# A change to a kernel

A Trainium2 kernel in raw Bass. Each change is traced through the code before it is run; then its result is given, and at the end why.

## The inputs

From the reference program:

~~~python
D_MODEL = 1024
BATCH = 1
SEQ = 512
DEPTH = 1
MEM_LEN = 256
CONV_W = 512
CONV_WIDTH = 3
ATT_HEADS = 8
ATT_DH = 64
ATT_W = ATT_HEADS * ATT_DH
MOBA_BLOCK = 256
MOBA_TOPK = 3
Q_CHUNK = 16
MEM_HEADS = 4
MEM_DH = 128
MEM_W = MEM_HEADS * MEM_DH
NUM_BUCKETS = 32
MAX_EXACT = NUM_BUCKETS // 2
MAX_DISTANCE = 1024
D_FF = 2816
FFN_CONV_WIDTH = 3
N_BRANCHES = 3
RMS_EPS = 1e-6
NEG = -1e30
IN_SPLITS = [CONV_W, CONV_W, CONV_W, ATT_W, ATT_W, ATT_W, MEM_W, D_MODEL, D_MODEL, D_MODEL]
IN_COLS = sum(IN_SPLITS)
IN_OFFSETS = list(np.cumsum(IN_SPLITS)[:-1])
HG_HEADS = 4
HG_DK = 128
HG_DV = 128
HG_WIDTH = HG_HEADS * HG_DV
SA_HEADS = 4
SA_DH = 64
SA_WIDTH = SA_HEADS * SA_DH
MEM_DH_2 = 64
MEM_WIDTH = MEM_HEADS * MEM_DH_2
MIX_WIDTH = HG_WIDTH + SA_WIDTH + MEM_WIDTH
IDX_HEADS = 8
IDX_DH = 64
TOPK_MAX = 256
N_MEM = 256
D_FF_2 = -(-8 * D_MODEL // (3 * 256)) * 256
CHUNK = 64
Q_BLOCK = 128
EPS = 1e-6
IN_WIDTH = sum(IN_SIZES)
f32 = jnp.float32
def setup_inputs(seed=0):
    out = dict(first_inputs(seed))
    for name, value in second_inputs(seed + 1).items():
        if name != "x":
            out[name + "_2"] = value
    return out
def setup_inputs(seed=0):
    import zlib
    import numpy as np
    out = dict(_drawn_inputs(seed))
    spreads = {}
    factors = {'g_mem': 7.573,
     'b_gate': 8.0,
     'ffn_conv_b': 5.857,
     'norm_mix_2': 6.531,
     'norm_mem_2': 41.967,
     'norm_ffn_2': 16.492,
     'hg_out_gain_2': 21.643,
     'sa_q_gain_2': 141.559,
     'sa_k_gain_2': 97.483,
     'mem_q_gain_2': 37.76,
     'mem_k_gain_2': 46.289}
    for name, (base, spread) in spreads.items():
        noise = np.random.default_rng([zlib.crc32(name.encode()), seed]).standard_normal(out[name].shape)
        drawn = base * np.exp(spread * noise) if base else spread * noise
        out[name] = __import__('jax').numpy.asarray(drawn.astype(out[name].dtype))
    for name, factor in factors.items():
        out[name] = (out[name] * factor).astype(out[name].dtype)
    return out
~~~

## The kernel

This version passes the check below. Parts that the changes do not touch are left out, as marked.

~~~python
import math
from contextlib import ExitStack
import numpy as np
import concourse.bass as bass
from concourse import mybir
F32 = mybir.dt.float32
F32R = mybir.dt.float32r
U8 = mybir.dt.uint8
ACT = mybir.ActivationFunctionType
ALU = mybir.AluOpType
AX = mybir.AxisListType
P = 128
# ... lines 13 to 18 left out
SLOT = 2048
COLS = SLOT // KT
DFF = 2816
FT = DFF // P
HEADS, DH = 8, 64
MHEADS, MDH = 4, 128
NB, NB_EXACT, NB_DIST = 32, 16, 1024
HG, HDK = 4, 128
SAH = 4
# ... lines 28 to 33 left out
VEC = {}
# ... lines 35 to 42 left out
LOADS = [("mem_kv", 4), ("qm", 2), ("v", 2), ("q", 2), ("k", 2), ("cc", 2), ("cv", 2), ("cb", 2),
         ("branch", 18), ("w_out", 4), ("mem_k2", 1), ("up", 22), ("down", 12), ("mem_v2", 1),
         ("iq", 2), ("idx", 1),
         ("hf", 2), ("hq", 2), ("sq", 1), ("sk", 1), ("mq", 1), ("sv", 1), ("hi", 2), ("hg", 2),
         ("w_out_2", 4), ("up_2", 22), ("down_2", 12)]
FIRST = {}
_at = 0
for _name, _n in LOADS:
    FIRST[_name] = _at
    _at += _n
NLOADS = _at
# ... lines 54 to 61 left out
TAIL = 18
NORM_HG = TAIL + 10
NLP = 4
PIECES = (0, 2, 4, KT)
LAG = 3
MEM_PRODUCTS = [72 * s // (MHEADS * TT + LAG + 1) for s in range(MHEADS * TT + LAG + 2)]
# ... lines 68 to 73 stand in the diff
CONV_AHEAD, CONV_BEHIND = 5, 4
CONV_PRODUCTS = [CONV_AHEAD + (12 * KT - CONV_AHEAD - CONV_BEHIND) * s // (HEADS * TT + LAG)
                 for s in range(HEADS * TT + LAG + 1)] + [12 * KT]
CONV_TILE = [min(s for s in range(len(CONV_PRODUCTS)) if CONV_PRODUCTS[s] >= KT * (t + 1)) for t in range(12)]
CONV_STEPS = CONV_TILE[1:10:2]
LOWS = [("mem", KT), ("x", KT), ("turn_mem", 4), ("turn_att", 4), ("conv", 4), ("merged", KT), ("mem_k2", KT),
# ... lines 80 to 90 left out
PLACE, PREVIOUS = [], []
for _m in range(NLOADS):
    _alternate = [_n for _n in range(_m) if _n not in OWN_PLACE]
    if _m in OWN_PLACE:
        PLACE.append(OWN_PLACE[_m][0])
        PREVIOUS.append(OWN_PLACE[_m][1])
    else:
        PLACE.append(len(_alternate) % 2)
        PREVIOUS.append(_alternate[-2] if len(_alternate) > 1 else None)
class Slot:
    def __init__(self, bank, before, ready, load, per=0, ready_per=0):
        self.bank, self.before, self.ready, self.load = bank, before, ready, load
        self.per, self.ready_per = per, ready_per
def plan_banks():
    used, told = [0] * 8, [0] * 8
    slot = {}
    def use(key, bank, load=None):
        if load is None:
            told[bank] += 1
        slot[key] = Slot(bank, used[bank], told[bank] if load is None else load + 1, load)
        used[bank] += 1
    def tiles(name, n, banks=(0, 1, 2, 3), first=None, per=1):
        for t in range(n):
            last = first is not None and t % per == per - 1
            use((name, t), banks[t % len(banks)], first + t // per if last else None)
# ... lines 116 to 118 left out
    def loop(name, banks, times, ends, loads):
        own = [b for c, b in enumerate(banks) if c not in ends]
        for c, b in enumerate(banks):
            if c in ends:
                slot[name, c] = Slot(b, used[b] + banks[:c].count(b), ends[c] + 1, ends[c], banks.count(b), loads)
            else:
                earlier = [x for e, x in enumerate(banks[:c]) if e not in ends].count(b)
# ... lines 126 to 143 left out
    tiles("mem_k", 4, first=0, per=2)
    use(("spread", "mem"), 6)
    tiles("mem_v", 4, (4, 5, 7, 6), first=2, per=2)
    tiles("qm", 4, first=FIRST["qm"], per=2)
# ... lines 148 to 150 left out
    tiles("v", 8, (2, 3), first=FIRST["v"], per=4)
# ... lines 152 to 155 left out
    tiles("k", 4, first=FIRST["k"], per=2)
    attention("att", HEADS * TT)
    tiles("cc", 4, (2, 3), first=FIRST["cc"], per=2)
    tiles("cv", 4, (2, 3), first=FIRST["cv"], per=2)
    tiles("cb", 4, (2, 3), first=FIRST["cb"], per=2)
    tiles("turn_att", 4)
    loop("branch", [0, 1, 2, 3, 4, 5, 6, 7] * 2, 3,
         {c: FIRST["branch"] + m for m, c in enumerate((1, 3, 7, 9, 11, 15))}, 6)
    tiles("w_out", KT, first=FIRST["w_out"], per=2)
# ... lines 165 to 168 left out
    tiles("up_second", 4, first=FIRST["up"] + 2, per=2)
# ... lines 170 to 172 left out
    tiles("mem_v2", 2, first=FIRST["mem_v2"], per=2)
    together("iq", FIRST["iq"])
    norm("x_2")
    use(("ik", 0), 6, FIRST["idx"])
    use(("iw", 0), 1)
    for w in range(len(IDX)):
        use(("idx", w), 4 + w % 4)
    tiles("turn_km", 2, (2, 3))
    tiles("hf", 4, first=FIRST["hf"], per=2)
    tiles("hq", 4, first=FIRST["hq"], per=2)
    for t in range(16):
        use((LEVEL_LOADS[t // 4], t % 4), t % 3, FIRST["sq"] + t // 4 if t % 4 == 3 else None)
# ... lines 185 to 187 left out
    for lv in range(LEVELS):
        tiles(("level", lv), 2, (4 + 2 * (lv % 2), 5 + 2 * (lv % 2)))
    attention("mem_2", 2 * SAH * TT)
    tiles("hi", 8, (2, 3), first=FIRST["hi"], per=4)
    tiles("hg", 8, (2, 3), first=FIRST["hg"], per=4)
# ... lines 193 to 196 left out
    tiles("w_out_2", KT, (4, 5, 0, 1), first=FIRST["w_out_2"], per=2)
# ... lines 198 to 202 left out
class Chain:
    def __init__(self, engine, sem):
        self.engine, self.sem, self.n, self.add = engine, sem, 0, 0
    def __call__(self, ins):
        ins.then_inc(self.sem, 1)
        self.n += 1
        self.engine.wait_ge(self.sem, self.n + self.add)
    def enter(self, i, per):
        self.start, self.per, self.add = self.n, per, i * per
    def leave(self, times):
        assert self.n - self.start == self.per, (self.n - self.start, self.per)
        self.n += self.per * (times - 1)
        self.add = 0
def build(nc, A, out):
    slot = plan_banks()
    ctx = ExitStack()
    with ctx:
# ... lines 220 to 226 left out
        raw = [at(f"raw{s}", (48 + 8 * s) * K, [SLOT]) for s in range(2)]
        w_hi = [at(f"w_hi{s}", (64 + 8 * s) * K, [SLOT], F32R) for s in range(2)]
        w_lo = [at(f"w_lo{s}", (80 + 8 * s) * K, [SLOT], F32R) for s in range(2)]
# ... lines 230 to 242 left out
        for s, own_at in enumerate((40, 56, 44, 0)):
            w_hi.append(at(f"w_hi_own{s}", AR + own_at * K, [SLOT], F32R))
            w_lo.append(at(f"w_lo_own{s}", AR + (own_at + 8) * K, [SLOT], F32R))
# ... lines 246 to 272 left out
        part = [at(f"part{s}", AR + (88 + 2 * s) * K, [S]) for s in range(2)]
# ... lines 274 to 317 left out
        row_2 = [at(f"row_2{s}", AR + (72 + 2 * s) * K, [S]) for s in range(NLP)]
        pT_2 = [at(f"pT_2{s}", AR + (46 + 50 * s) * K, [TT, P]) for s in range(2)]
        assert base + AR + 98 * K <= nc.sbuf_usable_end, (base, AR, nc.sbuf_usable_end)
        bank = [ctx.enter_context(nc.psum_tensor(f"bank{b}", [P, 512], F32)) for b in range(8)]
        def sem(name):
            return ctx.enter_context(nc.semaphore(name))
# ... lines 324 to 329 stand in the diff
        lead_in = [sem(f"lead_in{c}") for c in range(3)]
        hi_piece, lo_piece = sem("hi_piece"), sem("lo_piece")
        mem_tok_in, x_tok_in, tok_sums, mean_ready = (sem(x_) for x_ in ("mem_tok_in", "x_tok_in", "tok_sums",
                                                                         "mean_ready"))
        x_in = [sem("x_in0"), sem("x_in1")]
        vec_in, const_in, onehot_in = (sem(x_) for x_ in ("vec_in", "const_in", "onehot_in"))
# ... lines 336 to 376 left out
        def turn(key, i=None):
            return slot[key].before if i is None else slot[key].before + slot[key].per * i
        def completion(key, i=None):
            s_ = slot[key]
            value = s_.ready if i is None else s_.ready + s_.ready_per * i
            return (bank_ready[s_.bank] if s_.load is None else w_used), value
        def scores(w):
            unit, _, _, keys = UNITS[w]
            return slice(w % 2 * M, (w % 2 + 1) * M) if unit == "mem_2" else slice(0, keys)
        def values(w, width):
            return slice(w % 2 * width, (w % 2 + 1) * width) if w >= UNIT0["att"] else slice(0, width)
        def B(key):
            return bank[slot[key].bank]
        @block.sync
# ... lines 391 to 409 stand in the diff
                    sp.wait_ge(neg_max, UNIT0["att"] + 2 * TT * (pair - 1))
                src = A["bias_scratch"]
                for j in range(2):
                    sp.dma_start(toep[pair % 2][:, j, :],
                                 bass.AP(src.tensor, (2 * pair + j) * 1024, [[1, P], [1, 896]])
                                 ).then_inc(toep_in[pair % 2], 16)
            def lead_piece(c):
                piece = slice(PIECES[c], PIECES[c + 1])
                sp.dma_start(lead[:, piece, :, :], A["lead"][:, piece, :, :]).then_inc(lead_in[c], 16)
            def x_half(c):
                half = slice(c * KT // 2, (c + 1) * KT // 2)
                sp.dma_start(x[:, half, :], A["xT"][:, half, :]).then_inc(x_in[c], 16)
            sp.dma_start(vec[:, :], A["vec"]).then_inc(vec_in, 16)
            for c in range(3):
                lead_piece(c)
            load(1)
            load(2)
            sp.dma_start(mem_tok[:, :, :], A["mem_tok"].rearrange("(t p) d -> p t d", p=P)).then_inc(mem_tok_in, 16)
            sp.dma_start(ident[:, :], A["ident"]).then_inc(const_in, 16)
            sp.dma_start(onehot[0:NB + 1, :], A["onehot"]).then_inc(onehot_in, 16)
            sp.dma_start(relb[0:NB, :], A["rel_bias"]).then_inc(onehot_in, 16)
            x_half(0)
            sp.wait_ge(lo_ready, 2)
            load(3)
            x_half(1)
            sp.wait_ge(lo_ready, 3)
            load(4)
            sp.dma_start(x_tok[:, :, :], A["x_tok"].rearrange("(t p) d -> p t d", p=P)).then_inc(x_tok_in, 16)
            stream(5, FIRST["v"] + 2)
            sp.wait_ge(bank_free[slot["bias", 1].bank], turn(("bias", 1)) + 1)
            sp.dma_start(A["bias_scratch"], bias_row[0:HEADS, :]).then_inc(bias_saved, 16)
            sp.wait_ge(bias_saved, 16)
            toeplitz(0)
            toeplitz(1)
            stream(FIRST["v"] + 2, FIRST["cb"])
            toeplitz(2)
            stream(FIRST["cb"], FIRST["branch"])
            toeplitz(3)
            stream(FIRST["branch"], FIRST["w_out"] + 2)
            sp.wait_ge(w_used, FIRST["w_out"])
            sp.dma_start(mem2T[:, :, :], A["mem2T"][:, :, :]).then_inc(mem2_in, 16)
            stream(FIRST["w_out"] + 2, FIRST["down"] + 2)
            sp.wait_ge(w_used, FIRST["down"])
            sp.dma_start(mem2T[:, :, :], A["mem2T"][:, :, :]).then_inc(mem2_in, 16)
            stream(FIRST["down"] + 2, FIRST["idx"] + 1)
# ... lines 455 to 461 stand in the diff
            sp.wait_ge(stored, 16 * KT)
        @block.gpsimd
        def _(pool):
            nc.gpsimd.memset(ones[:, :], 1.0).then_inc(set_up, 1)
            pool.wait_ge(set_up, 1)
# ... lines 467 to 475 left out
            for u_ in (1, 3):
                last = ("O", UNIT0["mem_2"] - u_)
                pool.wait_ge(bank_free[slot[last].bank], turn(last) + 1)
# ... lines 479 to 493 left out
            nc.gpsimd.memset(skT[0][64:P, :, :], 0.0).then_inc(padded, 1)
            pool.wait_ge(padded, 5)
            pool.wait_ge(*completion(("turn_km", 1)))
            nc.gpsimd.memset(kmT[1][0:64, :, :], 0.0).then_inc(padded, 1)
            pool.wait_ge(padded, 6)
# ... lines 499 to 504 stand in the diff
            n = {"sq": 0, "heads": 0, "x": 0}
            def ready(key, i=None):
                act.wait_ge(*completion(key, i))
            def frees(key, ins):
                ins.then_inc(bank_free[slot[key].bank], 1)
            def round_w(m, i=None, per=0):
                if i is None:
                    if m >= NLOADS:
                        return
                    act.wait_ge(raw_full[m % 2], 16 * (m // 2 + m % 2))
                    if PREVIOUS[m] is not None:
                        act.wait_ge(w_used, PREVIOUS[m] + 1)
                else:
# ... lines 518 to 523 stand in the diff
                nc.scalar.activation(square[n["sq"] % 2][:, 0:src.shape[-1]], src, ACT.Square).then_inc(squared, 1)
                n["sq"] += 1
            def root(width, sem_in, value):
                act.wait_ge(sem_in, value)
                nc.scalar.activation(st[:, 1, 0:width], st[:, 0, 0:width], ACT.Sqrt).then_inc(root_ready, 1)
            def norm_root(name, tokens):
                root(tokens // P, bank_free[7], turn(("sum", name)) + 1)
            def raised(hi, src, gain, j):
                nc.scalar.activation(hi, src, ACT.Copy, scale=vcol(gain, j)).then_inc(rounded, 1)
            def keep_rms(name, dst, tokens=S):
                ready(("spread", name))
                frees(("spread", name), nc.scalar.activation(dst[:, 0:tokens], B(("spread", name))[:, 0:tokens],
                                                             ACT.Copy))
            def tokens_out(name, dst, first=0, count=TT):
                for t in range(first, first + count):
                    ready((name, t))
                    frees((name, t), nc.scalar.activation(dst(t), B((name, t))[:, 0:COLS], ACT.Copy,
                                                          scale=st[:, 5, t % TT:t % TT + 1]))
            def turned(name, tiles, dst, scale=1.0):
                for j in tiles:
                    ready((name, j))
                    nc.scalar.activation(dst(j), B((name, j))[:, :], ACT.Copy, scale=scale).then_inc(rounded, 1)
            def attention(kind, count, between=None):
                rb, tb = (row, pT) if kind in ("mem", "att") else (row_2, pT_2)
                for s in range(count + LAG):
                    if s >= LAG:
# ... lines 550 to 554 left out
                        frees(("T", w), nc.scalar.activation(
                            tb[w % 2][:, 0:keys // P, :], B(("T", w))[:, 0:keys].rearrange("p (c t) -> p c t", t=P),
                            ACT.Copy))
                    if s < count:
# ... lines 559 to 569 left out
                        scale = MDH ** -0.5 if kind == "mem" else 1.0
                        if kind == "mem_2":
                            scale = q_root[:, int(unit == "mem_2"), 0, SAH * i + h:SAH * i + h + 1]
                        nc.scalar.activation(rb[w % NLP][:, 0:keys], src, ACT.Exp, bias=mx[:, w % 8, 1:2], scale=scale,
                                             accum_out=mx[:, w % 8, 2:3]).then_inc(exp_ready, 1)
                    if between is not None:
# ... lines 576 to 586 left out
            for c in range(3):
                act.wait_ge(lead_in[c], 16)
                piece = slice(PIECES[c], PIECES[c + 1])
                nc.scalar.activation(w_hi[0][:, :].rearrange("p (k c) -> p k c", k=KT)[:, piece, :], lead[:, piece, 1, :],
                                     ACT.Copy).then_inc(hi_ready if c == 2 else hi_piece, 1)
# ... lines 592 to 599 left out
            for half_ in range(2):
                cut = slice(half_ * SLOT // 2, (half_ + 1) * SLOT // 2)
                nc.scalar.activation(w_hi[1][:, cut], raw[1][:, cut], ACT.Copy).then_inc(hi_ready if half_ else hi_piece, 1)
# ... lines 603 to 618 left out
            for m in range(2):
                for t in (2 * m, 2 * m + 1):
                    ready(("mem_v", t))
                    frees(("mem_v", t), nc.scalar.activation(mv[:, t % 2, m * COLS:(m + 1) * COLS],
                                                             B(("mem_v", t))[:, 0:COLS], ACT.Copy,
                                                             scale=st[:, 5, 8 + t % 2:9 + t % 2]))
# ... lines 625 to 628 left out
            for t in range(2):
                ready(("bias", t))
                frees(("bias", t), nc.scalar.activation(bias_row[0:HEADS, t * 512:(t + 1) * 512],
                                                        B(("bias", t))[0:HEADS, :], ACT.Copy))
# ... lines 633 to 652 left out
            for t in range(4):
                wait_own(("cb", t))
                nc.scalar.activation(br_hi[:, t, :], cy[:, t, :], ACT.Copy).then_inc(rounded, 1)
            def merged_hi(j):
                act.wait_ge(merge_add, 4 + 16 + j + 1)
                nc.scalar.activation(br_hi[:, j, :], merged[:, j, :], ACT.Copy).then_inc(rounded, 1)
# ... lines 659 to 707 left out
            def up_turn(name, it, i=None):
                for m in range(2):
# ... lines 710 to 713 left out
                    for c in (2 * m, 2 * m + 1):
# ... lines 715 to 719 left out
                        nc.scalar.activation(y[c][:, :], tap[c % 2][:, :], ACT.Identity,
                                             bias=vec[:, bass.ds(j + VEC["ffn_conv_b"], 1)],
                                             scale=vec[:, bass.ds(j + (VEC["ffn_conv_w"] + 2 * 2 * FT), 1)]
# ... lines 723 to 727 left out
                for c in range(2):
                    act.wait_ge(prod, 2 * it + (c + 1))
                    nc.scalar.activation(a_hi[:, bass.ds(1024 * it + 512 * c, 512)], y[2 + c][:, :], ACT.Copy
# ... lines 731 to 736 left out
            for g in range(4):
# ... lines 738 to 746 left out
                for j in (2 * g, 2 * g + 1):
                    ready(("down", j % 4), j // 4)
                    squares(B(("down", j % 4))[:, :])
                    frees(("down", j % 4), nc.scalar.activation(down[:, j * S:(j + 1) * S], B(("down", j % 4))[:, :],
                                                                ACT.Copy))
            norm_root("down", S + M)
            round_w(FIRST["idx"])
            act.wait_ge(rms_col, 3)
            def memory_out(key, t, bank_cols, dst, last):
                ready(key)
                ins = nc.scalar.activation(dst[:, t, :], B(key)[:, bank_cols], ACT.Copy,
                                           scale=st[:, 5, 10 + t:11 + t])
                if last:
                    frees(key, ins)
            for t in range(MT):
                memory_out(("mem_k2", 0), t, slice(t * M, (t + 1) * M), km_tok, t == MT - 1)
            for j in range(2):
                next_input("norm_mix_2", j)
            for t in range(MT):
                memory_out(("mem_v2", t), t, slice(0, M), vm, True)
# ... lines 767 to 774 left out
            nc.scalar.activation(iwT[64:64 + IDXH, :], B(("ik", 0))[64:64 + IDXH, :], ACT.Copy).then_inc(iw_rows, 1)
# ... lines 776 to 780 left out
            for t in range(TT):
                ins = nc.scalar.activation(iw[:, t, :], B(("iw", 0))[:, t * IDXH:(t + 1) * IDXH], ACT.Copy,
                                           scale=st[:, 5, 4 + t:5 + t])
            frees(("iw", 0), ins)
            for w, (i, h) in enumerate(IDX):
                ready(("idx", w))
# ... lines 787 to 789 left out
                frees(("idx", w), nc.scalar.activation(relu[w % 2][:, 0:keys], B(("idx", w))[:, 0:keys], ACT.Relu))
            def turned_heads(name, dst, gain):
                for f in range(2):
                    ready((name, f))
                    if name == "turn_sk":
                        nc.scalar.activation(dst[0][0:64, f, :], B((name, f))[0:64, :], ACT.Copy,
                                             scale=vcol(gain, 0)[0:64, :])
                        frees((name, f), nc.scalar.activation(dst[1][64:P, f, :], B((name, f))[64:P, :], ACT.Copy,
                                                              scale=vcol(gain, 0)[64:P, :]))
                        continue
                    frees((name, f), nc.scalar.activation(dst[:, f, :], B((name, f))[:, :], ACT.Copy,
                                                              scale=vcol(gain, 0)))
            round_w(FIRST["hf"] + 1)
            for odd in range(2):
                rows_ = slice(64 * odd, 64 * odd + 64)
                for f in range(2):
                    ready(("turn_km", f))
                    ins = nc.scalar.activation(kmT[odd][rows_, f, :], B(("turn_km", f))[rows_, 0:M], ACT.Copy,
                                               scale=vcol("mem_k_gain", 0)[rows_, :])
# ... lines 809 to 817 left out
            link(nc.scalar.activation(abs_z[:, :], abs_z[:, :], ACT.Exp, scale=-1.0))
# ... lines 819 to 827 left out
            nc.scalar.activation(kk[:, :], sfx[:, :], ACT.Exp, scale=-1.0).then_inc(kk_ready, 1)
            for lv in range(LEVELS):
# ... lines 830 to 838 left out
                nc.scalar.activation(pairs(z[lv % 2])[:, :, 0, :], pairs(sfx)[:, :, 0, :], ACT.Exp, scale=-1.0
# ... lines 840 to 847 left out
                if lv in (0, 3, 5):
                    round_w(FIRST["sq"] + {0: 2, 3: 3, 5: 4}[lv])
                if lv in (1, 3, 5):
                    head_root(TT * SAH)
                if lv == LEVELS - 1:
                    act.wait_ge(suffix_ready, LEVELS)
                    ready(("self", HG - 1))
                    nc.scalar.activation(kk[:, :], sfx[:, :], ACT.Exp, scale=-1.0).then_inc(decayed, 1)
                if lv in (2, 4, 6):
# ... lines 857 to 862 stand in the diff
                if s % 2 == 0 and 2 <= s <= 16:
                    if s == 2:
                        ready((("level", LEVELS - 1), 1))
                    tokens_out("hi", lambda t: v_hg[:, t % 4, t // 4 * COLS:(t // 4 + 1) * COLS], first=s // 2 - 1,
                               count=1)
                if s % 2 == 0 and 18 <= s <= 32:
# ... lines 869 to 873 left out
                    nc.scalar.activation(g_tok[t // TT][:, t % TT, :],
                                         B(("hg", t))[:, 0:COLS], ACT.Copy, scale=half_)
                    if t >= 2:
                        act.wait_ge(gate_done, t - 1)
                    ins = nc.scalar.activation(th[t % 2][:, :], B(("hg", t))[:, 0:COLS], ACT.Tanh, scale=half_)
                    frees(("hg", t), ins)
                if s == 1:
                    act.wait_ge(prefix_ready, LEVELS)
# ... lines 882 to 887 stand in the diff
                    frees(("turn_kd", c), nc.scalar.activation(kT[:, c, :, :], B(("turn_kd", c))[:, :]
                                                               .rearrange("p (h d) -> p h d", d=HDK), ACT.Copy))
                if TAIL + 6 <= s < TAIL + 10:
                    c = s - TAIL - 6
                    ready(("o_hg", c))
                    if c >= 2:
                        act.wait_ge(summed, n["sq"] - 1)
                    nc.scalar.activation(hg_sq[c % 2][:, :], B(("o_hg", c))[:, :], ACT.Square).then_inc(squared, 1)
                    n["sq"] += 1
                    frees(("o_hg", c), nc.scalar.activation(mix[:, c, MIX_HG:MIX_SA], B(("o_hg", c))[:, :], ACT.Copy))
# ... lines 898 to 904 left out
            for m in range(4):
                round_w(FIRST["w_out_2"] + m + 1)
                for j in (2 * m, 2 * m + 1):
                    if j == KT - 1:
                        round_w(FIRST["up_2"] + 1)
                    wait_own(("w_out_2", j))
# ... lines 911 to 915 left out
            def up_2_turn(name, i=None):
                it = 0 if i is None else i + 1
                if i is not None:
# ... lines 919 to 922 left out
                if i is not None:
# ... lines 924 to 926 left out
                for c in range(2):
                    act.wait_ge(prod, FT + 2 * it + (c + 1))
                    nc.scalar.activation(a_hi[:, bass.ds(1024 * it + 512 * c, 512)], y[2 + c][:, :], ACT.Copy
# ... lines 930 to 936 left out
        def _(dve):
# ... lines 938 to 945 left out
            def split_w(m, i=None, per=0):
                if i is None and m >= NLOADS:
                    return
                dve.wait_ge(hi_ready, m + 1 if i is None else m + 1 + per * i)
                nc.vector.tensor_tensor(w_lo[PLACE[m]][:, :], raw[m % 2][:, :], w_hi[PLACE[m]][:, :].bitcast(F32),
                                        ALU.subtract).then_inc(lo_ready, 1)
            def split_part(m, part):
                if part == 0:
                    dve.wait_ge(hi_ready, m + 1)
                cut = slice(part * SLOT // 2, (part + 1) * SLOT // 2)
                ins = nc.vector.tensor_tensor(w_lo[PLACE[m]][:, cut], raw[m % 2][:, cut],
                                              w_hi[PLACE[m]][:, cut].bitcast(F32), ALU.subtract)
                if part == 1:
                    ins.then_inc(lo_ready, 1)
            def add_squares(first, tokens=S, into=None):
                into = ssq if into is None else into
# ... lines 962 to 965 left out
                else:
                    dve.wait_ge(summed, n["sum"])
                    nc.vector.tensor_tensor(into[:, 0:tokens], into[:, 0:tokens], src, ALU.add).then_inc(summed, 1)
                n["sum"] += 1
            def add_two_squares():
                dve.wait_ge(squared, n["sum"] + 2)
                nc.vector.tensor_tensor(ssq[:, :], ssq[:, :], square[(n["sum"] + 1) % 2][:, :], ALU.add
                                        ).then_inc(summed, 2)
                n["sum"] += 2
            def inverse_root(width, spread=False):
# ... lines 976 to 982 left out
                last = nc.vector.scalar_tensor_tensor(out=r, in0=rr, scalar=1.5, in1=r, op0=ALU.add, op1=ALU.mult)
                if spread:
                    n["inv"] += 1
                    last.then_inc(inv_ready, 1)
                    dve.wait_ge(inv_ready, n["inv"])
                else:
                    link(last)
            def norm_scale(name, tokens, keep=None, extra=0):
                width = (tokens + extra) // P
                ready(("sum", name))
                frees(("sum", name), nc.vector.tensor_scalar(st[:, 0, 0:width], B(("sum", name))[:, 0:width],
                                                             1.0 / D, EPS, ALU.mult, ALU.add))
# ... lines 995 to 998 left out
                if keep is not None:
# ... lines 1000 to 1004 left out
            def low_part(lo, src, hi, key=None):
                n["low"] += 1
                dve.wait_ge(rounded, n["low"])
                nc.vector.tensor_tensor(lo, src, hi.bitcast(F32), ALU.subtract).then_inc(split, 1)
                if key is not None:
                    dve.wait_ge(split, n["low"])
                    dve.sem_inc(bank_free[slot[key].bank], 1)
            def low_gained(lo, src, gain, hi, j):
# ... lines 1013 to 1016 left out
            def residual(name, src, gain, next_gain, lows_free):
                spread = B(("spread", name))[:, :]
                def scale(j):
# ... lines 1020 to 1026 left out
                def add(j):
# ... lines 1028 to 1031 left out
                    nc.vector.tensor_tensor(x[:, j, :], x[:, j, :], src(j), ALU.add).then_inc(x_ready, 1)
# ... lines 1033 to 1060 left out
            def attention(kind, count, bias_of, dst, between=None):
                rb = row if kind in ("mem", "att") else row_2
                for s in range(count + LAG + 1):
# ... lines 1064 to 1074 left out
                    elif s < count:
# ... lines 1076 to 1079 left out
                        scale = -1.0
                        if kind == "mem_2":
                            scale = q_root[:, 0, 1, SAH * i + h:SAH * i + h + 1]
                        if UNITS[w][0] == "mem":
                            link(nc.vector.reduce_max(mx[:, w % 8, 0:1], S_, AX.X))
                            scale = -MDH ** -0.5
# ... lines 1086 to 1131 left out
            for c in range(3):
                piece = slice(PIECES[c], PIECES[c + 1])
                if c == 2:
                    dve.wait_ge(hi_ready, 1)
# ... lines 1136 to 1138 left out
                nc.vector.tensor_tensor(tiled(w_lo), lead[:, piece, 1, :], tiled(w_hi).bitcast(F32), ALU.subtract
                                        ).then_inc(lo_ready if c == 2 else lo_piece, 1)
                for j in range(PIECES[c], PIECES[c + 1]):
                    low_gained(mn_lo[:, j, :], lead[:, j, 0, :], "g_mem", mn_hi[:, j, :], j)
            for half_ in range(2):
                if half_:
                    dve.wait_ge(hi_ready, 2)
                else:
                    dve.wait_ge(hi_piece, 3)
                cut = slice(half_ * SLOT // 2, (half_ + 1) * SLOT // 2)
                nc.vector.tensor_tensor(w_lo[1][:, cut], raw[1][:, cut], w_hi[1][:, cut].bitcast(F32), ALU.subtract
                                        ).then_inc(lo_ready if half_ else lo_piece, 1)
# ... lines 1151 to 1196 left out
            def conv_branch(s):
# ... lines 1198 to 1209 left out
                part_, t = divmod(CONV_TILE.index(s), 4)
# ... lines 1211 to 1229 left out
            def merges(i, last=False):
                for half in range(2):
# ... lines 1232 to 1240 left out
                    for t in range(4):
# ... lines 1242 to 1246 left out
                        dve.sem_inc(bank_free[4 + t], 1)
                        dve.wait_ge(merge_add, 4 + 4 * half + t + 8 * i)
                        nc.vector.tensor_tensor(merged[:, 4 * half + t, :], merged[:, 4 * half + t, :],
                                                part[t % 2][:, :], ALU.add).then_inc(merge_add, 1)
# ... lines 1251 to 1279 left out
            def up_turn(name, it, i=None):
                for m in range(2):
# ... lines 1282 to 1288 left out
                    for c in (2 * m, 2 * m + 1):
# ... lines 1290 to 1296 left out
                        nc.vector.scalar_tensor_tensor(
                            out=y[c][:, 2:], in0=tap[c % 2][:, 0:S - 2], scalar=vec[:, bass.ds(2 * it + col, 1)],
                            in1=y[c][:, 2:], op0=ALU.mult, op1=ALU.add).then_inc(conv_done, 1)
# ... lines 1300 to 1315 left out
            for g in range(4):
# ... lines 1317 to 1323 left out
                for c in range(2) if g == 3 else ():
                    split_w(FIRST["iq"] + c)
# ... lines 1326 to 1331 left out
            split_w(FIRST["idx"])
            def head_norm(src, sq, tokens, keep=None):
# ... lines 1334 to 1337 left out
                link(nc.vector.tensor_reduce(st[:, 0, 0:width], heads(sq), AX.X, ALU.add))
                link(nc.vector.tensor_scalar(st[:, 0, 0:width], st[:, 0, 0:width], 1.0 / 64, EPS, ALU.mult, ALU.add))
                dve.sem_inc(heads_ms, 1)
                inverse_root(width)
                if keep is not None:
# ... lines 1343 to 1348 left out
            split_w(FIRST["hf"])
# ... lines 1350 to 1361 left out
            for w, (i, h) in enumerate(IDX):
                keys = P * (i + 1)
                wait_free(("idx", w))
                if w:
                    dve.wait_ge(relu_used, w)
                nc.vector.scalar_tensor_tensor(out=sel[:, i, 0:keys], in0=relu[w % 2][:, 0:keys],
                                               scalar=iw[:, i, h:h + 1], in1=sel[:, i, 0:keys], op0=ALU.mult,
                                               op1=ALU.add).then_inc(relu_used, 1)
            dve.wait_ge(relu_used, len(IDX))
            for i in range(1, TT):
                link(nc.vector.tensor_tensor(sel[:, i, P * i:P * (i + 1)], sel[:, i, P * i:P * (i + 1)], causal[:, :],
                                             ALU.add))
            def top_keys(first, last):
                for r in range(first, last):
# ... lines 1376 to 1382 left out
            for m in range(2):
                if m == 0:
                    split_w(FIRST["hf"] + 1)
# ... lines 1386 to 1388 left out
                split_w(FIRST["hf"] + m + 2)
                top_keys(5 * m, 5 * m + 5)
            for m in range(2):
                if m == 0:
                    dve.wait_ge(log_in, 4)
                    dve.wait_ge(log_ready, 1)
                    link(nc.vector.scalar_tensor_tensor(out=sfx[:, :], in0=lf[:, :], scalar=0.0, in1=abs_z[:, :],
                                                        op0=ALU.max, op1=ALU.add))
# ... lines 1397 to 1401 left out
                split_w(FIRST["hq"] + m + 2)
# ... lines 1403 to 1412 left out
            def keep_level(lv):
                l_, rows = 1 << lv, slice(0, LEVEL_ROWS[lv])
# ... lines 1415 to 1428 left out
            for lv in range(LEVELS):
# ... lines 1430 to 1440 left out
                nc.vector.tensor_tensor(pairs(lf)[:, :, 1, :], pairs(lf)[:, :, 1, :],
                                        pairs(lf)[:, :, 0, half - 1:half].to_broadcast([P, blocks, half]),
                                        ALU.add).then_inc(prefix_ready, 1)
                if lv == 0:
                    for h in range(HG):
                        keep(h, LEVELS, ("self", h))
                    for h in range(HG):
                        wait_free(("self", h))
                else:
# ... lines 1450 to 1465 stand in the diff
                        link(nc.vector.tensor_copy(
                            e_last[:, :, :], lf[:, :].rearrange("p (h c t) -> p h c t", h=HG, t=P)[:, :, :, P - 1]))
                    cut = slice((s - 4) * S, (s - 2) * S)
                    link(nc.vector.tensor_tensor(qf[:, cut], qf[:, cut], lf[:, cut], ALU.mult))
                if TAIL + 3 <= s < TAIL + 6:
# ... lines 1471 to 1475 left out
                    else:
                        for h in range(HG):
                            ins = nc.vector.scalar_tensor_tensor(
                                out=state[:, c, h, :], in0=state[:, c - 1, h, :], scalar=e_last[:, h, c:c + 1],
                                in1=B(("state", c))[:, h * HDK:(h + 1) * HDK], op0=ALU.mult, op1=ALU.add)
                        link(ins)
                    dve.sem_inc(bank_free[slot["state", c].bank], 1)
                    dve.sem_inc(state_ready, 1)
                if TAIL + 6 <= s < TAIL + 10:
                    c = s - TAIL - 6
                    dve.wait_ge(squared, n["sum"] + 1)
                    nc.vector.tensor_reduce(st[:, 0, HG * c:HG * (c + 1)], hg_sq[c % 2][:, :]
                                            .rearrange("p (h d) -> p h d", d=HDK), AX.X, ALU.add).then_inc(summed, 1)
                    n["sum"] += 1
                if s == NORM_HG - 1:
                    dve.wait_ge(summed, n["sum"])
                    link(nc.vector.tensor_scalar(st[:, 0, :], st[:, 0, :], 1.0 / HDK, EPS, ALU.mult, ALU.add))
                    dve.sem_inc(heads_ms, 1)
# ... lines 1494 to 1496 left out
                if s % 2 == 0 and 18 <= s <= 32:
# ... lines 1498 to 1500 left out
                    nc.vector.scalar_tensor_tensor(out=g_, in0=th[t % 2][:, :], scalar=1.0, in1=g_, op0=ALU.add,
# ... lines 1502 to 1518 left out
            for j in range(2, KT):
                if j < 6:
                    low_gained(mo_lo[:, j, :], B(("turn_mix", j))[:, :], "hg_out_gain", mo_hi[:, j, :], 0)
                    dve.wait_ge(split, n["low"])
                    dve.sem_inc(bank_free[slot["turn_mix", j].bank], 1)
                else:
                    turned("turn_mix", (j,), lambda j: mo_hi[:, j, :], lambda j: mo_lo[:, j, :])
            for m in range(4):
                split_w(FIRST["w_out_2"] + m + 1)
                for j in (2 * m, 2 * m + 1):
                    ready(("w_out_2", j))
                    frees(("w_out_2", j), nc.vector.tensor_tensor(x[:, j, :], B(("w_out_2", j))[:, :], x[:, j, :],
                                                                  ALU.add))
                for j in (2 * m, 2 * m + 1):
                    if j == KT - 1:
                        split_w(FIRST["up_2"] + 1)
# ... lines 1535 to 1537 left out
            split_w(FIRST["up_2"] + 2)
            wait_free(("spread", "ffn_2"))
            def up_2_turn(name, i=None):
                it = 0 if i is None else i + 1
                if i is not None:
                    split_w(FIRST["up_2"] + 4, i, 2)
# ... lines 1544 to 1547 left out
                if i is not None:
                    split_w(FIRST["up_2"] + 5, i, 2)
                else:
                    split_w(FIRST["up_2"] + 3)
# ... lines 1552 to 1567 left out
            for g in range(4):
                for m in range(3):
                    split_w(FIRST["down_2"] + 3 * g + m + 2)
                for j in (2 * g, 2 * g + 1):
                    ready(("down_2", j % 4), j // 4)
                    frees(("down_2", j % 4), nc.vector.tensor_tensor(x[:, j, :], B(("down_2", j % 4))[:, :],
                                                                     x[:, j, :], ALU.add))
        @block.tensor
        def _(pe):
            n = {"inv": 0, "heads": 0}
            def claim(key, i=None):
                if slot[key].before or i is not None:
                    pe.wait_ge(bank_free[slot[key].bank], turn(key, i))
# ... lines 1581 to 1587 stand in the diff
                return nc.tensor.matmul(o, ll, rh, start=False, stop=last)
            def w(m, hi, ktiles=KT):
                return (w_hi if hi else w_lo)[PLACE[m]][:, :].rearrange("p (k c) -> p k c", k=ktiles)
            def feature_tile(o, m, c, ah, al, tokens=S, ktiles=KT, fresh=None, first=True, last=True, kk_=None,
                             inside=None):
                for kt in range(kk_ or ktiles):
                    if fresh is not None:
                        pe.wait_ge(split, fresh + kt + 1)
                    cs = slice(c * P, (c + 1) * P)
                    ins = product(o[:, 0:tokens], w(m, 1, ktiles)[:, kt, cs], w(m, 0, ktiles)[:, kt, cs], ah(kt),
                                  al(kt), first and kt == 0, last and kt == (kk_ or ktiles) - 1)
                    if inside is not None:
                        inside(kt)
                return ins
            def token_tile(o, m, t, ah, al, lo=0, hi=COLS, fresh=None, inside=None):
                ts = slice(t * P, (t + 1) * P)
                for kt in range(KT):
                    if fresh is not None:
                        pe.wait_ge(split, fresh + kt + 1)
                    ins = product(o, ah[:, kt, ts], al[:, kt, ts], w(m, 1)[:, kt, lo:hi], w(m, 0)[:, kt, lo:hi],
                                  kt == 0, kt == KT - 1)
                    if inside is not None:
# ... lines 1610 to 1620 left out
            def norm_sum(name, tokens, *sources):
# ... lines 1622 to 1625 left out
                for c, col in enumerate(columns_):
# ... lines 1627 to 1636 left out
            def together(name, first, fresh, norm_name, lag):
                for step in range(KT + lag):
                    for group in ((0, 1),) if lag == 0 else ((0,), (1,)):
# ... lines 1640 to 1642 left out
                        tiles_ = [(load, c) for load in group for c in range(2)]
                        if kt == 0:
                            for load in group:
                                weights(first + load)
                                claim((name, 2 * load))
                                claim((name, 2 * load + 1))
                        pe.wait_ge(rounded, fresh + kt + 1)
                        for load, c in tiles_:
                            cs, o = slice(c * P, (c + 1) * P), B((name, 2 * load + c))[:, :]
                            nc.tensor.matmul(o, w(first + load, 1)[:, kt, cs], h_hi[:, kt, :], start=kt == 0, stop=False)
                            nc.tensor.matmul(o, w(first + load, 0)[:, kt, cs], h_hi[:, kt, :], start=False, stop=False)
                        pe.wait_ge(split, fresh + kt + 1)
                        for load, c in tiles_:
                            cs, o = slice(c * P, (c + 1) * P), B((name, 2 * load + c))[:, :]
                            ins = nc.tensor.matmul(o, w(first + load, 1)[:, kt, cs], h_lo[:, kt, :], start=False,
                                                   stop=kt == KT - 1)
                            if kt == KT - 1:
                                done((name, 2 * load + c), ins)
# ... lines 1661 to 1672 left out
            def head_pair(first):
# ... lines 1674 to 1678 left out
                for e in range(2):
                    rows = slice(64 * e, 64 * e + 64)
# ... lines 1681 to 1683 left out
            def attention(kind, count, qk, vv, between=None):
                rb, tb = (row, pT) if kind in ("mem", "att") else (row_2, pT_2)
                for s in range(count + LAG + 1):
                    if LAG <= s < count + LAG and UNITS[UNIT0[kind] + s - LAG][0] in ("mem", "mem_2"):
                        u_ = UNIT0[kind] + s - LAG
                        pe.wait_ge(exp_ready, u_ + 1)
                        pe.sem_inc(bank_free[slot["S", u_].bank], 1)
# ... lines 1691 to 1956 left out
                done(("idx", w_), nc.tensor.matmul(B(("idx", w_))[:, 0:P * (i + 1)], iq[:, h // 2, i * P:(i + 1) * P],
                                                   ik[h % 2][:, 0:P * (i + 1)], start=True, stop=True))
# ... lines 1959 to 2109 left out
                    done(key, feature_tile(B(key), FIRST["w_out_2"] + m, c, lambda kt: mo_hi[:, kt, :],
                                           lambda kt: mo_lo[:, kt, :]))
# ... lines 2112 to 2128 left out
    for lv in range(LEVELS):
# ... lines 2130 to 2137 left out
def lay_out_weights(a):
# ... lines 2139 to 2152 left out
    hq, hf, hi, hg, sq, sk, sv, iq, ik, iw, mq = (w_in2[:, o[j]:o[j + 1]] for j in range(11))
    idx = packed(np.pad(np.concatenate([ik, iw], 1), ((0, 0), (0, COLS - 72))))
# ... lines 2155 to 2197 left out
~~~

## The check

Each version is built for the chip and then run in the instruction-level simulator with its race detector on. The run must end, and the outputs must be finite and agree with the reference within bounds. A version can fail by a data race, a semaphore race, a deadlock, NaN or inf, wrong values, a read of memory that it has not written, or a refusal by the build. The simulator fills memory that was never written with NaN and refuses most reads of bytes that still belong to an earlier tile.

## Change 1, to the kernel above

~~~diff
--- before.py
+++ after.py
@@ -68,6 +68,7 @@
 VALUE_STEPS = [min(s for s in range(len(MEM_PRODUCTS)) if MEM_PRODUCTS[s] >= KT * (t + 1)) for t in range(8)]
 LEVEL_LOADS = ("sq", "sk", "mq", "sv")
 LEVEL_PRODUCTS = (32, 46, 60, 74, 88, 102, 115, 128)
+BY_DMA = range(FIRST["mq"], FIRST["w_out_2"] + 1)
 TURNS = {60: "turn_sq", 92: "turn_sk", 122: "turn_mq"}
 LEVEL_ROUNDS = (0, 0, 2, 0, 1, 0, 1)
 LEVEL_ROWS = (P, P, P, P, P - 16, P - 32, P - 64)
@@ -324,6 +325,8 @@
         raw_full = [sem(f"raw_full{s}") for s in range(2)]
         hi_ready = sem("hi_ready")
         lo_ready = sem("lo_ready")
+        minus_hi = sem("minus_hi")
+        lo_added = sem("lo_added")
         w_used = sem("w_used")
         bank_ready = [sem(f"bank_ready{b}") for b in range(8)]
         bank_free = [sem(f"bank_free{b}") for b in range(8)]
@@ -391,19 +394,19 @@
         def _(sp):
             def load(n):
                 sp.dma_start(raw[n % 2][:, :], A["weights"][n, :, :]).then_inc(raw_full[n % 2], 16)
-            def stream(first, last):
+            def stream(first, last, by_dma=0):
                 if first % 2:
-                    sp.wait_ge(lo_ready, first - 1)
+                    sp.wait_ge(lo_ready, first - 1 - by_dma)
                     load(first)
                     first += 1
                 turns = (last - first) // 2
                 with sp.Fori(0, turns) as i:
                     for c in range(2):
-                        sp.wait_ge(lo_ready, first + c - 1 + 2 * i)
+                        sp.wait_ge(lo_ready, first + c - 1 - by_dma + 2 * i)
                         sp.dma_start(raw[c][:, :], A["weights"][bass.ds(first + c + 2 * i, 1), :, :]
                                      .rearrange("n p c -> p (n c)")).then_inc(raw_full[c], 16)
                 if (last - first) % 2:
-                    sp.wait_ge(lo_ready, last - 2)
+                    sp.wait_ge(lo_ready, last - 2 - by_dma)
                     load(last - 1)
             def toeplitz(pair):
                 if pair >= 2:
@@ -455,7 +458,11 @@
             sp.wait_ge(w_used, FIRST["mem_v2"])
             sp.dma_start(masks[:, :, :], A["masks"]).then_inc(mask_in, 16)
             sp.dma_start(causal[:, :], A["causal"]).then_inc(mask_in, 16)
-            stream(FIRST["idx"] + 1, NLOADS)
+            stream(FIRST["idx"] + 1, BY_DMA[0] + 2)
+            for n_, m in enumerate(BY_DMA):
+                sp.wait_ge(lo_added, 32 * (n_ + 1))
+                load(m + 2)
+            stream(BY_DMA[-1] + 3, NLOADS, len(BY_DMA))
             for j in range(KT):
                 sp.wait_ge(bank_free[j % 4], turn(("down_2", j % 4), j // 4) + 1)
                 sp.dma_start(out.rearrange("(k p) t -> k p t", p=P)[j, :, :], x[:, j, :]).then_inc(stored, 16)
@@ -499,6 +506,14 @@
             pool.wait_ge(log_used, 1)
             nc.gpsimd.memset(skT[1][0:64, :, :], 0.0).then_inc(padded, 1)
             pool.wait_ge(padded, 7)
+            for n_, m in enumerate(BY_DMA):
+                if n_:
+                    pool.wait_ge(lo_added, 32 * n_)
+                for part in range(2):
+                    cut = slice(part * SLOT // 2, (part + 1) * SLOT // 2)
+                    pool.wait_ge(minus_hi, 2 * n_ + part + 1)
+                    nc.gpsimd.dma_start(w_lo[PLACE[m]][:, cut], raw[m % 2][:, cut], accum_op=ALU.add
+                                        ).then_inc(lo_added, 16)
         @block.scalar
         def _(act):
             link = Chain(act, act_step)
@@ -518,6 +533,12 @@
                     act.wait_ge(raw_full[m % 2], 16 * (m // 2 + m % 2) + 8 * per * i)
                     act.wait_ge(w_used, m - 1 + per * i)
                 nc.scalar.activation(w_hi[PLACE[m]][:, :], raw[m % 2][:, :], ACT.Copy).then_inc(hi_ready, 1)
+            def minus_part(m, part):
+                if part == 0:
+                    act.wait_ge(hi_ready, m + 1)
+                cut = slice(part * SLOT // 2, (part + 1) * SLOT // 2)
+                nc.scalar.activation(w_lo[PLACE[m]][:, cut], w_hi[PLACE[m]][:, cut].bitcast(F32), ACT.Copy,
+                                     scale=-1.0).then_inc(minus_hi, 1)
             def squares(src, after_first=False):
                 if n["sq"] >= 2:
                     act.wait_ge(summed, n["sq"] - (2 if after_first else 1))
@@ -857,6 +878,9 @@
                     name, dst, gain = (("turn_sq", sqT, "sa_q_gain"), ("turn_sk", skT, "sa_k_gain"),
                                        ("turn_mq", mqT, "mem_q_gain"))[lv // 2 - 1]
                     turned_heads(name, dst, gain)
+                if lv in (0, 3, 5):
+                    for part in range(2):
+                        minus_part(FIRST["sq"] + {0: 2, 3: 3, 5: 4}[lv], part)
             for t in range(LEVEL_PRODUCTS[LEVELS - 1] // KT, 16):
                 tokens_out("sv", lambda t: sv[:, t, :], first=t % 4, count=1)
             def value_gate_tail(s):
@@ -882,6 +906,9 @@
                     nc.scalar.activation(lf[:, :], lf[:, :], ACT.Exp).then_inc(up_ready, 1)
                 if s in (0, 8, 16, 24):
                     round_w(FIRST["hi"] + s // 8 + 1)
+                for part in range(2):
+                    if s - part in (1, 9, 17, 25):
+                        minus_part(FIRST["hi"] + s // 8 + 1, part)
                 if TAIL <= s < TAIL + 3:
                     c = s - TAIL
                     ready(("turn_kd", c))
@@ -1450,16 +1477,11 @@
                     keep_level(lv - 1)
                 if lv in (1, 3, 5):
                     head_norm(tok[1], tok_sq, S, (0, None, 1)[lv // 2])
-                if lv in (1, 4, 6):
-                    split_w(FIRST["sq"] + {1: 2, 4: 3, 6: 4}[lv])
                 top_keys(20 + sum(LEVEL_ROUNDS[:lv]), 20 + sum(LEVEL_ROUNDS[:lv + 1]))
             keep_level(LEVELS - 1)
             def value_gate_tail(s):
                 if 1 <= s <= 28 - sum(LEVEL_ROUNDS):
                     top_keys(19 + sum(LEVEL_ROUNDS) + s, 20 + sum(LEVEL_ROUNDS) + s)
-                for part_ in range(2):
-                    if s - part_ in (0, 8, 16, 24):
-                        split_part(FIRST["hi"] + (s - part_) // 8 + 1, part_)
                 if s in (4, 6):
                     if s == 4:
                         dve.wait_ge(up_ready, LEVELS + 1)
@@ -1581,7 +1603,11 @@
             def done(key, ins):
                 ins.then_inc(completion(key)[0], 1)
             def weights(m, i=None, per=0):
-                pe.wait_ge(lo_ready, m + 1 if i is None else m + 1 + per * i)
+                if m in BY_DMA:
+                    pe.wait_ge(lo_added, 32 * (m - BY_DMA[0] + 1))
+                    return
+                done_ = m + 1 - (len(BY_DMA) if m > BY_DMA[-1] else 0)
+                pe.wait_ge(lo_ready, done_ if i is None else done_ + per * i)
             def product(o, lh, ll, rh, rl, first, last):
                 nc.tensor.matmul(o, lh, rh, start=first, stop=False)
                 nc.tensor.matmul(o, lh, rl, start=False, stop=False)
~~~

### Trace

1. Hunks in order.
 - `BY_DMA = range(FIRST["mq"], FIRST["w_out_2"] + 1)`: a new list of loads.
 - Two new semaphores, `minus_hi` and `lo_added`.
 - `stream` gains `by_dma`, subtracted from its `lo_ready` waits.
 - The last SP stream is split in three, with a middle part on `lo_added`, filling `raw`.
 - The pool queue gets accumulating DMAs `raw` -> `w_lo`, two halves per load.
 - ScalarE gets `minus_part`, writing `w_lo = -w_hi`, with calls in the level loop and in `value_gate_tail`.
 - VectorE loses `split_w` at lv 1, 4, 6 and `split_part` in the tail.
 - PE `weights` waits on `lo_added` for these loads and on a reduced `lo_ready` after them.

2. Load numbers, from summing `LOADS`: mem_kv 0, qm 4, v 6, q 8, k 10, cc 12, cv 14, cb 16, branch 18, w_out 36, mem_k2 40, up 41, down 63, mem_v2 75, iq 76, idx 78, hf 79, hq 81, sq 83, sk 84, mq 85, sv 86, hi 87, hg 89, w_out_2 91, up_2 95, down_2 117, `NLOADS` 129. So `BY_DMA` is 85..91, seven loads.

3. Do the removed splits equal the added ones? Removed: `FIRST["sq"] + {1: 2, 4: 3, 6: 4}` gives 85, 86, 87, and `FIRST["hi"] + (s - part_) // 8 + 1` at 0, 8, 16, 24 gives 88..91. Added: `{0: 2, 3: 3, 5: 4}` gives 85, 86, 87. In the tail, s = 1, 2 give 87 + 0 + 1 = 88, s = 9, 10 give 89, s = 17, 18 give 90, s = 25, 26 give 91. Part 1 at s = 2 passes `s - part` = 1, with `s // 8` still 0. The ScalarE attention loop runs 32 + 3 = 35 steps, so s = 26 is reached. The sets match.

4. `lo_ready` counts. Through load 84 it is 85, since `split_w(FIRST["hq"] + m + 2)` covers 83 and 84. Load 92 makes it 86, which is 92 + 1 - 7. `weights` uses `m + 1 - len(BY_DMA)` for m > 91, so 86 for 92; the looped up_2 loads subtract the same 7. `split_w` itself waits on `hi_ready`, still incremented for the seven loads by `round_w`. Any further `lo_ready` wait in PE lines left out cannot be checked.

5. SP loads. `stream(79, 87)`: 79 is odd, waits 78, loads 79. Then three turns, 80..85; load 85 waits `lo_ready` 84, so load 83 is split. The remainder waits 85 and loads 86, after load 84. The middle part for m = 85 waits `lo_added` 32 and loads 87; m = 88 waits 128 and loads 90; m = 91 waits 224 and loads 93. Then `stream(94, 129, 7)`: load 94 waits 94 - 1 - 7 = 86, which is load 92 split. The last, 128, waits 129 - 2 - 7 = 120 = 126 + 1 - 7. In the middle part no `raw` half is refilled before the DMA that reads it is done, because that DMA is what increments `lo_added`.

6. Could `lo_added` be met by the wrong DMA? Both halves of one load are in flight together with 16 each. The Trainium skill's DMA page warns that two DMAs sharing a semaphore can fill one another's counts. Every wait here is a multiple of 32, and `pool.wait_ge(lo_added, 32 * n_)` keeps the next pair unissued until both earlier halves have landed. A count of 32 therefore needs all increments of both. That closes it.

7. Data order around the accumulate. ScalarE: `round_w` waits `raw_full` and `w_used` of `PREVIOUS[m]`, writes `w_hi`, increments `hi_ready`; `minus_part` waits `hi_ready` m + 1, so its own engine's write has completed, then writes `w_lo` and increments `minus_hi`. For m = 85 no other round falls between, so the count is 86 as waited. Pool waits `minus_hi` 2n + part + 1: 1, 2 for 85; 7, 8 for 88; 13, 14 for 91. The DMA therefore starts after the ScalarE write of exactly its half, and `raw` is covered through the same chain. PE waits 32 × (n + 1), so it sees finished `w_lo` and `w_hi`. The place's previous reader is covered by `w_used`, taken by ScalarE before `minus_part` on the same queue. For a load in `OWN_PLACE` the arena contents are in left-out lines.

8. Is there a cycle? Level loop: `round_w(85)` at lv 0 needs load 85, which needs load 83's split, before the levels. Minus 85 follows at the end of lv 0. PE reaches mq at product 64, in the step going from 60 to 74, later than that. `round_w(86)` at lv 3 needs only load 84's split. `round_w(87)` at lv 5 needs load 87, behind `lo_added` 32, which is behind minus 85 at lv 0. `round_w(88)` at s = 0 needs `lo_added` 64, from minus 86 at lv 3.

9. Tail: `round_w(89)` at s = 8 needs 96, from lv 5. `round_w(90)` at s = 16 needs 128, from s = 1, 2. `round_w(91)` at s = 24 needs 160, from s = 9, 10. Loads 92 and 93 need 192 and 224, from s = 18 and s = 26. For consumers, ScalarE takes hi tile 4 (load 88) at s = 10 and its minus came at s = 2. At s = 18 hg tile 0 (load 89) follows the minus at s = 10; at s = 26 tile 4 (load 90) follows s = 18. All sources precede the waits.

10. Can the pool queue arrive late? Its DMAs follow `pool.wait_ge(log_used, 1)` and the `skT[1]` memset. The incrementing line of `log_used` is left out. The memset fills the other half of `skT`, whose turned rows ScalarE writes at lv 4, but that alone does not place `log_used` in the program. No printed line makes it depend on load 85's low part.

11. Legality. The skill gives per-element accumulate to SWDGE only, and a float32r destination always casts, also SWDGE only. The call is `nc.gpsimd.dma_start(..., accum_op=ALU.add)` from F32 `raw` to F32R `w_lo`, so the issuing queue satisfies both. Whether accumulate and cast combine in one DMA the Trainium skill does not say; that remains a risk of refusal. Each half is 128 partitions of 1024 contiguous elements, inside the stated 2048-element CCE limit; each destination element is named once. No other DMA touches those bytes at the time. ScalarE writing F32R from a `bitcast(F32)` view with an immediate scale is an ordinary SBUF activation.

12. Value. `-w_hi` is representable, as `w_hi` already is; adding `raw` gives `raw - w_hi`, what the subtraction gave, rounded to float32r at the same destination.

13. Removed VectorE waits. `split_w` carried `wait_ge(hi_ready, m + 1)`, which also showed VectorE how far ScalarE was. The printed neighbours carry their own waits: `up_ready` at s = 4, `squared` in the tail, `gate_done` for the gates. Those in left-out lines cannot be judged. VectorE's remaining tail work does not touch `w_lo` of these loads.

14. Weighing. Counts, refill order and dependencies all close. The riskiest access is the accumulate into `w_lo`, closed by `pool.wait_ge(minus_hi, 2 * n_ + part + 1)` before it and the `lo_added` wait in `weights` after it. The remaining doubts are accumulation into F32R being refused and an implicit order lost with the removed VectorE waits. The forecast is that the version passes.

Verdict before the run: it passes the check (chance of passing: 73 in 100).

### Result

The version passed the check. It also gave the right result on a Trainium2 chip.

## Why change 1 passed

A near version failed with a semaphore race:

~~~text
SemaphoreRace: Pool (I-450) increments semaphore 103:lo_ready from 85 to 86 and is not ordered after SP (I-10792)'s wait for it >= 85, which can be met by DVE (I-3866) (incremented it to 85) and also by this update: on hardware the wait may pass after either.
~~~

From that version to this one (the hunks that bear on the fault; one other is left out):

~~~diff
--- before.py
+++ after.py
@@ -403,9 +403,9 @@
                 with sp.Fori(0, turns) as i:
                     for c in range(2):
-                        sp.wait_ge(lo_ready, first + c - 1 + 2 * i)
+                        sp.wait_ge(lo_ready, first + c - 1 - by_dma + 2 * i)
                         sp.dma_start(raw[c][:, :], A["weights"][bass.ds(first + c + 2 * i, 1), :, :]
                                      .rearrange("n p c -> p (n c)")).then_inc(raw_full[c], 16)
                 if (last - first) % 2:
-                    sp.wait_ge(lo_ready, last - 2)
+                    sp.wait_ge(lo_ready, last - 2 - by_dma)
                     load(last - 1)
             def toeplitz(pair):
@@ -459,5 +459,9 @@
             sp.dma_start(masks[:, :, :], A["masks"]).then_inc(mask_in, 16)
             sp.dma_start(causal[:, :], A["causal"]).then_inc(mask_in, 16)
-            stream(FIRST["idx"] + 1, NLOADS)
+            stream(FIRST["idx"] + 1, BY_DMA[0] + 2)
+            for n_, m in enumerate(BY_DMA):
+                sp.wait_ge(lo_added, 32 * (n_ + 1))
+                load(m + 2)
+            stream(BY_DMA[-1] + 3, NLOADS, len(BY_DMA))
             for j in range(KT):
                 sp.wait_ge(bank_free[j % 4], turn(("down_2", j % 4), j // 4) + 1)
@@ -504,4 +508,6 @@
             pool.wait_ge(padded, 7)
             for n_, m in enumerate(BY_DMA):
+                if n_:
+                    pool.wait_ge(lo_added, 32 * n_)
                 for part in range(2):
                     cut = slice(part * SLOT // 2, (part + 1) * SLOT // 2)
@@ -509,6 +515,4 @@
                     nc.gpsimd.dma_start(w_lo[PLACE[m]][:, cut], raw[m % 2][:, cut], accum_op=ALU.add
                                         ).then_inc(lo_added, 16)
-                pool.wait_ge(lo_added, 32 * (n_ + 1))
-                pool.sem_inc(lo_ready, 1)
         @block.scalar
         def _(act):
@@ -1600,5 +1604,9 @@
                 ins.then_inc(completion(key)[0], 1)
             def weights(m, i=None, per=0):
-                pe.wait_ge(lo_ready, m + 1 if i is None else m + 1 + per * i)
+                if m in BY_DMA:
+                    pe.wait_ge(lo_added, 32 * (m - BY_DMA[0] + 1))
+                    return
+                done_ = m + 1 - (len(BY_DMA) if m > BY_DMA[-1] else 0)
+                pe.wait_ge(lo_ready, done_ if i is None else done_ + per * i)
             def product(o, lh, ll, rh, rl, first, last):
                 nc.tensor.matmul(o, lh, rh, start=first, stop=False)
~~~

The easiest break is the counter on which SP, Pool and PE learn that a low part is complete. The near version's Pool queue ended each load with `pool.sem_inc(lo_ready, 1)`, although VectorE increments `lo_ready` as well. Load 85 may be fetched once `lo_ready` is 84, so by that wait Pool's work on load 85 need not follow VectorE's split of load 84. In that version SP's wait before load 86 asks for `80 + 0 - 1 + 6` = 85, likely the wait that the message names. The message reports that DVE's increment to 85 or Pool's could meet it. If Pool's came first, load 86 could overwrite `raw[0]` while load 84's split still reads it (not run).

Here that `sem_inc` is gone. Of the printed lines only VectorE increments `lo_ready`, and SP and PE wait on `lo_added` for the seven loads. On `lo_added`, `pool.wait_ge(lo_added, 32 * n_)` holds each pair until the former 32 increments have arrived, so a wait for a multiple of 32 has one meaning. The rule for the wait comes from the message; the skill's DMA page separately warns about two DMAs in flight sharing one semaphore.

The trace in hindsight. The forecast was right. Step 6 holds: two halves share one full count, and the Pool wait separates the pairs. Steps 4 and 5 recounted correctly, but no step asked whether `lo_ready` keeps a single incrementing engine, the near version's fault.

Step 8 is false in "needs only load 84's split": `round_w(86)` also waits `act.wait_ge(w_used, PREVIOUS[m] + 1)`, a wait the diff leaves alone. Step 13 is false in listing `gate_done` among VectorE's printed waits: the printed wait, `act.wait_ge(gate_done, t - 1)`, is ScalarE's.

Steps 7, 10 and 13 leave `OWN_PLACE`, `log_used` and some VectorE waits open on left-out lines. Step 9's mapping of hg tiles to s = 18 and 26 also rests on left-out lines.

The result settles that an accumulating DMA from F32 into F32R is accepted (step 11), and that no deadlock came from `log_used` here.

To carry over. When part of a stream of buffer loads moves to another engine or to DMA, check for each waited value that every increment the wait does not count is ordered after the wait or after the increments it counts. A shared counter fed by two engines, waited for at a value that the increments of either can meet, needs that order, or a separate semaphore, with full-count waits where DMAs increment it.
